# A change to a kernel

A Trainium2 kernel in Tile. Each change is traced through the code before it is run; then its result is given, and at the end why.

## The inputs

From the reference program:

~~~python
D_MODEL = 2048
BATCH = 1
SEQ = 256
DEPTH = 1
D_MIX = D_MODEL
RWKV_HEAD = 64
RWKV_WIDTH = D_MIX // 2
RWKV_HEADS = RWKV_WIDTH // RWKV_HEAD
DECAY_LORA = 64
AAA_LORA = 64
GATE_LORA = 160
GN_EPS = 64e-5
QK_NOPE = 128
QK_ROPE = 64
V_HEAD = 128
MLA_WIDTH = D_MIX - RWKV_WIDTH
MLA_HEADS = MLA_WIDTH // V_HEAD
Q_LORA = 512
KV_LORA = 512
ROPE_THETA = 10000.0
Q_BLOCK = 128
D_FF = 5632
CONV_W = 3
NORM_EPS = 1e-6
NEG_INF = -1e30
IN_SPLITS = (RWKV_WIDTH, RWKV_WIDTH, RWKV_WIDTH, DECAY_LORA, AAA_LORA, GATE_LORA,
             Q_LORA, KV_LORA, QK_ROPE)
D_IN = sum(IN_SPLITS)
RWKV_SHIFT_DIM = 3 * RWKV_WIDTH + DECAY_LORA + AAA_LORA + GATE_LORA
kernel_name = 'hybrid_rwkv7_mla_convglu'
~~~

The reference program's inputs, by name, type and shape:

~~~text
x: float32 [1, 256, 2048]
positions: int32 [1, 256]
attn_norm_g: float32 [1, 2048]
w_in: float32 [1, 2048, 4448]
rwkv_mu: float32 [1, 3360]
rwkv_w0: float32 [1, 1024]
rwkv_w2: float32 [1, 64, 1024]
rwkv_a0: float32 [1, 1024]
rwkv_a2: float32 [1, 64, 1024]
rwkv_g2: float32 [1, 160, 1024]
rwkv_k_k: float32 [1, 1024]
rwkv_k_a: float32 [1, 1024]
rwkv_r_k: float32 [1, 16, 64]
rwkv_gn_w: float32 [1, 1024]
rwkv_gn_b: float32 [1, 1024]
mla_q_norm_g: float32 [1, 512]
mla_w_uq: float32 [1, 512, 1536]
mla_kv_norm_g: float32 [1, 512]
mla_w_ukv: float32 [1, 512, 2048]
w_out: float32 [1, 2048, 2048]
ffn_norm_g: float32 [1, 2048]
ffn_w_gate: float32 [1, 2048, 5632]
ffn_w_up: float32 [1, 2048, 5632]
ffn_conv_w: float32 [1, 3, 5632]
ffn_conv_b: float32 [1, 5632]
ffn_w_down: float32 [1, 5632, 2048]
final_norm_g: float32 [2048]
~~~

## The kernel

This version passes the check below. Parts that the changes do not touch are left out, as marked.

~~~python
import math
from contextlib import ExitStack
import numpy as np
import concourse.bass as bass
import concourse.tile as tile
from concourse import mybir
from concourse._compat import with_exitstack
F32 = mybir.dt.float32
F32R = mybir.dt.float32r
BF16 = mybir.dt.bfloat16
I32 = mybir.dt.int32
AF = mybir.ActivationFunctionType
ALU = mybir.AluOpType
AX = mybir.AxisListType
P = 128
T = 256
DM = 2048
KT = DM // P
F = 5632
NFT = F // P
NIN = 35
EPS = 1e-6
GN_EPS = 64e-5
EXPH = math.exp(-0.5)
SC = 192.0 ** -0.5
MAGIC = 12582912.0
VOFF = {}
# ... lines 28 to 32 left out
NVEC = _o
C_ID, C_MK, C_CAUS, C_BLK, C_INVF, NCST = 0, 128, 256, 384, 386, 387
def _two_pi_parts():
    from fractions import Fraction
    tp = Fraction(314159265358979323846264338327950288419716939937510, 10 ** 50) * 2
    out = []
    for lsb in (9, 21, 33):
        c = Fraction(int(tp * 2 ** lsb), 2 ** lsb)
        out.append(float(c))
        tp -= c
    c3r = Fraction(out[2]) + tp
    return out[0], out[1], out[2], float(c3r), float(tp)
@with_exitstack
def hybrid_layer(ctx: ExitStack, tc: tile.TileContext, a: dict, out: bass.AP):
    nc = tc.nc
    V, S, PE = nc.vector, nc.scalar, nc.tensor
    PSUM = bass.MemoryType.PSUM
    sb = ctx.enter_context(tc.tile_pool(name="sb", bufs=1))
    ps = ctx.enter_context(tc.tile_pool(name="ps", bufs=1, space=PSUM))
    dr = ctx.enter_context(tc.tile_pool(name="dr", bufs=1, space=bass.MemoryType.DRAM))
    uid = [0]
    def nm(s):
        uid[0] += 1
        return f"{s}{uid[0]}"
    NT2, NAT, NS4, NRAW, NHI, NLO, NMM, NCH, NT1 = 3, 2, 21, 3, 3, 3, 3, 3, 7
    def s4(dt=F32, n="s4"):
        return sb.tile([P, 1024], dt, tag="s4", name=nm(n), bufs=NS4)
    def sv(n):
        return sb.tile([P, 1024], F32, tag="sv", name=nm(n), bufs=3)
    def a8(n, dt=F32R):
        return sb.tile([P, 8, T], dt, tag="a8", name=nm(n), bufs=4)
    def hl4(n):
        return a8(n).rearrange("p (k s) t -> p k s t", s=2)
    def t1(n, w=T, dt=F32):
        return sb.tile([P, 260], dt, tag="t1", name=nm(n), bufs=NT1)[:, :w]
    def t2(n, w=T, dt=F32):
        return sb.tile([P, 384], dt, tag="t2", name=nm(n), bufs=NT2)[:, :w]
    def st(n, w):
        return sb.tile([P, 32], F32, tag="st", name=nm(n), bufs=8)[:, :w]
    def mm(n="mm"):
        return ps.tile([P, 512], F32, tag="mm", name=nm(n), bufs=NMM)
    def ch(n="ch"):
        return ps.tile([P, 512], F32, tag="ch", name=nm(n), bufs=NCH)
    def at(n="at"):
        return ps.tile([P, 512], F32, tag="at", name=nm(n), bufs=NAT)
    def con(shape, n, dt=F32):
        return sb.tile(shape, dt, name=n, bufs=1)
# ... lines 80 to 83 left out
    pad2 = con([P, 8], "pad2")
    nc.gpsimd.memset(pad2, 0.0)
    vec = con([P, NVEC], "vec")
    cst = con([P, NCST], "cst")
    def vv(name, i, rows=slice(0, P)):
        return vec[rows, VOFF[name] + i:VOFF[name] + i + 1]
    ident = cst[:, C_ID:C_ID + P]
    gmask = cst[:, C_MK:C_MK + P]
    blk2 = cst[:, C_BLK:C_BLK + 2]
    nc.scalar.dma_start(vec, a["vec"])
    def piece(src, dst=None):
        raw = sb.tile([P, 1024], F32, tag="raw", name=nm("raw"), bufs=NRAW)
        last_w[0] = nc.sync.dma_start(raw, src).ins
        if dst is None:
            hi = sb.tile([P, 1024], F32R, tag="hi", name=nm("hi"), bufs=NHI)
            lo = sb.tile([P, 1024], F32R, tag="lo", name=nm("lo"), bufs=NLO)
        else:
            hi, lo = (dst.rearrange("p k t -> p (k t)")[:, q * 1024:(q + 1) * 1024] for q in range(2))
        S.copy(hi, raw)
        last_lo[0] = V.tensor_tensor(lo, raw, hi.bitcast(F32), ALU.subtract).ins
        return hi, lo
    def xsplit(g):
        raw = s4(n="xraw").rearrange("p (k t) -> p k t", k=4)
        nc.sync.dma_start(raw, xT[:, g * 4:(g + 1) * 4, :])
        for j in range(4):
            k = g * 4 + j
            h = xs_[g][:, j, 0, :]
            S.activation(h, raw[:, j, :], AF.Copy, scale=vv("ag", k))
            last_x[0] = V.scalar_tensor_tensor(xs_[g][:, j, 1, :], raw[:, j, :], vv("ag", k),
                                               h.bitcast(F32), ALU.mult, ALU.subtract).ins
        return raw
    last_w, last_lo, last_x = [None], [None], [None]
    pend = []
    def flush(every=False):
        now = [f for n, f in pend if n == 0 or every]
        pend[:] = [(n - 1, f) for n, f in pend if n > 0 and not every]
        for f in now:
            f()
    def prod_b(acc, pieces, act, kt0, n, first, last):
        hi, lo = pieces
        for j in range(n):
            PE.matmul(acc, hi[:, j * P:(j + 1) * P], act(kt0 + j), start=first and j == 0, stop=False,
                      skip_group_check=True)
        for j in range(n):
            PE.matmul(acc[:, :T], lo[:, j * P:(j + 1) * P], act(kt0 + j)[:, 0, :], start=False,
                      stop=last and j == n - 1, skip_group_check=True)
    def prod_c(acc, pieces, act, kt0, n, first, last):
        hi, lo = pieces
        acc = acc[:, :T]
        for j in range(n):
            for s in range(2):
                PE.matmul(acc, hi[:, j * P:(j + 1) * P], act(kt0 + j)[:, s, :], start=first and j == 0 and s == 0,
                          stop=False, skip_group_check=True)
        for j in range(n):
            PE.matmul(acc, lo[:, j * P:(j + 1) * P], act(kt0 + j)[:, 0, :], start=False,
                      stop=last and j == n - 1, skip_group_check=True)
    def joined(dst, acc, scale, rows=slice(0, P)):
        S.copy(dst, acc[rows, T:])
        V.tensor_tensor(dst, acc[rows, :T], dst, ALU.add)
        V.tensor_tensor(dst, dst, scale[rows], ALU.mult)
    def prod_a(accs, pieces, act_hi, act_lo, kt0, n, first, last, tbs=(0, 1)):
        hi, lo = pieces
        for j in range(n):
            wh, wl = hi[:, j * 512:(j + 1) * 512], lo[:, j * 512:(j + 1) * 512]
            for tb in tbs:
                ah = act_hi(kt0 + j)[:, tb * P:(tb + 1) * P]
                al = act_lo(kt0 + j)[:, tb * P:(tb + 1) * P]
                PE.matmul(accs[tb], ah, wh, start=first and j == 0, stop=False)
                PE.matmul(accs[tb], ah, wl, start=False, stop=False)
                PE.matmul(accs[tb], al, wh, start=False, stop=last and j == n - 1)
    x_hl = lambda k: xs_[k // 4][:, k % 4, :, :]
    def in_tile(i, pf=mm):
        acc = pf()
        for h in range(2):
            prod_c(acc, piece(a["win"][i, h]), x_hl, h * 8, 8, h == 0, h == 1)
        flush()
        return acc
    def rsqrt(src, scale, eps, w, eng=None, part=None):
        e = eng or nc.gpsimd
        m, y, t = st("rm", w), st("ry", w), st("rt", w)
        if part is None:
            e.tensor_scalar(m, src, 0.5 * scale, 0.5 * eps, ALU.mult, ALU.add)
        else:
            e.tensor_scalar(part, part, 0.5 * scale, 0.5 * eps, ALU.mult, ALU.add)
            e.tensor_scalar(m, src, 0.5 * scale, part, ALU.mult, ALU.add)
        e.tensor_scalar(y.bitcast(I32), m.bitcast(I32), -0.5, float(0x5f3759df - 2 ** 22 - 2 ** 31), ALU.mult, ALU.add)
        for _ in range(3):
            if e is V and w == 1:
                V.scalar_tensor_tensor(t, y, m, y, ALU.mult, ALU.mult)
            else:
                e.tensor_tensor(t, y, y, ALU.mult)
                e.tensor_tensor(t, t, m, ALU.mult)
            if e is V:
                V.scalar_tensor_tensor(y, t, -1.5, y, ALU.add, ALU.mult)
            else:
                e.tensor_scalar(t, t, -1.5, None, ALU.add)
                e.tensor_tensor(y, y, t, ALU.mult)
        return y
    def bcast(rs, dst, pf=ch, tf=t1):
        pb = pf("rsb")
        for tb in range(2):
            dg = tf("dg", P)
            V.tensor_scalar(dg, ident, rs[:, tb:tb + 1], None, ALU.mult)
            PE.matmul(pb[:, tb * P:(tb + 1) * P], ones, dg, start=True, stop=True)
        return V.tensor_copy(dst, pb[:, :T]).ins
    def sq_acc(pss, sq, first, last):
        for tb in range(2):
            PE.matmul(pss[tb][:, 0:2], sq[:, tb * P:(tb + 1) * P], ones[:, 0:2], start=first, stop=last)
    def sq_rs(pss, n):
        m = st("ssm", 2)
        for tb in range(2):
            V.tensor_copy(m[:, tb:tb + 1], pss[tb][:, 0:1])
        return rsqrt(m, 1.0 / n, EPS, 2)
    cosR = con([P, T], "cosR")
    sinR = con([P, T], "sinR")
    def rope_tables():
        rp = [t2("rp", 384) for _ in range(2)]
        rp = [u[:, q * 64:(q + 1) * 64] for u in rp for q in range(4)]
        posi = rp.pop().bitcast(I32)
        nc.gpsimd.dma_start(posi, a["pos"])
        c1, c2, c3, c3r, c4r = _two_pi_parts()
        tpi = 2.0 * math.pi
        ang, k0, kh, lo, w = rp[:5]
        with tc.issue_after(last_x[0]):
            V.tensor_copy(ang, posi)
        V.tensor_scalar(ang, ang, cst[:, C_INVF:C_INVF + 1], None, ALU.mult)
        def rnd(dst, src, scale):
            V.tensor_scalar(dst, src, scale, MAGIC, ALU.mult, ALU.add)
            V.tensor_scalar(dst, dst, MAGIC, None, ALU.subtract)
        def fms(k, c, x=ang, o=ang):
            V.scalar_tensor_tensor(o, k, -c, x, ALU.mult, ALU.add)
        e24, e12 = 2.0 ** 24, 2.0 ** 12
        rnd(k0, ang, 1.0 / (tpi * e24))
        fms(k0, c1 * e24)
        fms(k0, c2 * e24)
        rnd(kh, ang, 1.0 / (tpi * e12))
        fms(kh, c1 * e12)
        fms(kh, c2 * e12)
        fms(k0, c3 * e24)
        V.tensor_scalar(lo, kh, c3r * e12, None, ALU.mult)
        V.scalar_tensor_tensor(lo, k0, c4r * e24, lo, ALU.mult, ALU.add)
        V.tensor_tensor(w, ang, lo, ALU.subtract)
        rnd(w, w, 1.0 / tpi)
        fms(w, c1)
        fms(w, c2)
        V.tensor_tensor(ang, ang, lo, ALU.subtract)
        fms(w, c3r)
        V.tensor_scalar(ang, ang, 3.1415925, -3.1415925, ALU.min, ALU.max)
        sn, cn = rp[5:7]
        S.activation(sn, ang, AF.Sin)
        S.activation(cn, ang, AF.Sin, scale=0.5)
        S.activation(cn, cn, AF.Square)
        V.tensor_scalar(cn, cn, -2.0, 1.0, ALU.mult, ALU.add)
        for b in range(4):
            bs = slice(b * 32, b * 32 + 32)
            for r in range(4):
                ro = slice(r * 32, r * 32 + 32)
                nc.gpsimd.tensor_copy(cosR[ro, b * 64:(b + 1) * 64], cn[bs])
                if r % 2:
                    nc.gpsimd.tensor_copy(sinR[ro, b * 64:(b + 1) * 64], sn[bs])
                else:
                    nc.gpsimd.tensor_scalar(sinR[ro, b * 64:(b + 1) * 64], sn[bs], -1.0, None, ALU.mult)
    def sigmoid_(t, rows=slice(0, P)):
        S.activation(t[rows], t[rows], AF.Tanh, scale=0.5)
        V.tensor_scalar(t[rows], t[rows], 0.5, 0.5, ALU.mult, ALU.add)
# ... lines 249 to 251 left out
    S.activation(warm, ones[:, 0:2], AF.Sin)
    acc0 = [mm(), mm(), at()]
    pcs = {}
    wt0 = (0, 25, 26)
    ssx = st("ssx", 4)
    kacc = {}
    def sums(h):
        for tb in range(2):
            t, o = s4(n="xt"), h * 2 + tb
            nc.sync.dma_start(t, a["x"][tb * P:(tb + 1) * P, h * 1024:(h + 1) * 1024])
            S.activation(t, t, AF.Square, accum_out=ssx[:, o:o + 1])
    with tc.manual_schedule(engines={mybir.EngineType.SP}):
        for g in range(4):
# ... lines 265 to 267 left out
            if g % 2 == 0:
                for i in range(2):
                    pcs[i, g // 2] = piece(a["win"][wt0[i], g // 2])
            for i in range(2):
                hl = tuple(u[:, (g % 2) * 512:(g % 2 + 1) * 512] for u in pcs[i, g // 2])
                prod_c(acc0[i], hl, x_hl, g * 4, 4, g == 0, g == 3)
        for h in range(2):
            prod_c(acc0[2], piece(a["win"][26, h]), x_hl, h * 8, 8, h == 0, h == 1)
        sums(0)
        kacc[0] = in_tile(1)
        dve0 = last_lo[0]
        sums(1)
        kacc[1] = in_tile(2, ch)
        rope_tables()
        lora = s4(n="lora")
        nc.sync.dma_start(lora, a["lora"])
    rsB = sb.tile([P, T], F32, tag="rsB", name="rsB", bufs=1)
    V.tensor_tensor(ssx[:, 0:2], ssx[:, 0:2], ssx[:, 2:4], ALU.add)
    bcast(rsqrt(ssx[:, 0:2], 1.0 / DM, EPS, 2, V), rsB)
    om_mu = con([P, 27], "om_mu")
    nkk = con([P, 8], "nkk")
    hkk = con([P, 8], "hkk")
    hka = con([P, 8], "hka")
    om_ka = con([P, 8], "om_ka")
    hw0 = con([P, 16], "hw0")
    brk = con([P, 8, 2], "brk")
    with tc.issue_after(dve0):
        V.tensor_scalar(om_mu, vec[:, VOFF["mu"]:VOFF["mu"] + 27], -1.0, 1.0, ALU.mult, ALU.add)
        V.tensor_scalar(nkk, vec[:, VOFF["kk"]:VOFF["kk"] + 8], -1.0, None, ALU.mult)
        V.tensor_scalar(hkk, vec[:, VOFF["kk"]:VOFF["kk"] + 8], 0.5, None, ALU.mult)
# ... lines 298 to 302 left out
    cmb = con([P, 3 * P], "cmb", BF16)
    nc.gpsimd.memset(cmb[:, P:2 * P], 0.0)
    idb = con([P, P], "idb", BF16)
    with tc.issue_after(dve0):
        for b in (0, 2):
            V.tensor_copy(cmb[:, b * P:(b + 1) * P], cst[:, C_CAUS:C_CAUS + P])
        V.tensor_copy(idb, ident)
    cmask = t1("cmask")
    nc.gpsimd.memset(cmask, 1.0)
    nc.gpsimd.memset(cmask.rearrange("p (c t) -> p c t", t=64)[:, :, 0:1], 0.0)
    def shifted(acc, i, rows=slice(0, P), dst=None):
        h = t1("h", 257)
        nc.gpsimd.memset(h[rows, 0:1], 0.0)
        V.tensor_tensor(h[rows, 1:257], acc[rows, :T], rsB[rows], ALU.mult)
        o = t1("sh") if dst is None else dst
        S.activation(o[rows], h[rows, 1:257], AF.Copy, scale=om_mu[rows, i:i + 1])
        V.scalar_tensor_tensor(o[rows], h[rows, 0:256], vv("mu", i, rows), o[rows], ALU.mult, ALU.add)
        return o
    sg1 = con([P, T], "sg1")
    sg2 = con([P, T], "sg2")
    kpe = [con([P, T], f"kpe{h}") for h in range(2)]
    for h in range(2):
        nc.gpsimd.memset(kpe[h], 0.0)
    wa = shifted(acc0[0], 0)
    S.activation(wa[0:64], wa[0:64], AF.Tanh)
    shifted(acc0[1], 25, dst=sg1)
    sigmoid_(sg1)
    AR = [s4(n="AR").rearrange("p (g c s t) -> p g c s t", g=2, c=4, s=2) for _ in range(4)]
    BK = [s4(n="BK").rearrange("p (g c s t) -> p g c s t", g=2, c=4, s=2) for _ in range(4)]
    PC = con([P, 8, 4], "PC")
    def kv_(pp, g):
        return BK[pp][:, g, :, 0, :]
    def bv_(pp, g):
        return BK[pp][:, g, :, 1, :]
    def decay(pp):
        tw, ta, pi = (s4(n=u)[:, 0:2 * T] for u in ("tw", "ta", "pi"))
        pw, pa = ch("lw"), ch("la")
        for g in range(2):
            p = pp * 2 + g
            cs = slice(g * T, (g + 1) * T)
            for rows, dst in ((slice(0, 64), pw), (slice(64, 128), pa)):
                PE.matmul(dst[:, cs], lora[rows, p * P:(p + 1) * P], wa[rows], start=g == 0, stop=True,
                          skip_group_check=True)
        for g in range(2):
            p = pp * 2 + g
            cs = slice(g * T, (g + 1) * T)
            S.activation(tw[:, cs], pw[:, cs], AF.Tanh, bias=hw0[:, p:p + 1], scale=0.5)
            S.activation(ta[:, cs], pa[:, cs], AF.Tanh, bias=hw0[:, 8 + p:9 + p], scale=0.5)
        S.activation(tw, tw, AF.Copy, bias=0.5, scale=0.5)
# ... lines 352 to 354 left out
        S.activation(pi, tw, AF.Exp, scale=EXPH)
# ... lines 356 to 367 left out
    shifted(acc, 26, rows=slice(64, 96), dst=sg2)
# ... lines 369 to 377 left out
    DP = (0, 0, 2, 4)
    ssP = ch("ssP")
    for p in range(8):
        pp, g = p // 2, p % 2
# ... lines 382 to 388 left out
        S.activation(sq, k, AF.Square, scale=vv("kk", p))
        def key_ss(p=p, sq=sq):
            for w in range(2):
                PE.matmul(ssP[:, w * 16 + p * 2:w * 16 + p * 2 + 2], sq[:, w * P:(w + 1) * P], blk2,
                          start=True, stop=True)
# ... lines 394 to 401 left out
    def key_norms():
        mt0 = st("mt0", 32)
        for h in range(2):
            for r in range(2):
                V.tensor_scalar(mt0[h * 64:h * 64 + 64].rearrange("p (w r q) -> p w r q", w=2, r=2)[:, :, r, :],
                                ssP[r * 64:r * 64 + 64, 0:32].rearrange("p (w q h) -> p w q h", w=2, h=2)[:, :, :, h],
                                1e-24, None, ALU.max)
        V.reciprocal(mtok, mt0)
    def key_norms_p():
        pmt = ch("pmt")
        PE.transpose(pmt[0:32, 0:P], mtok, ident)
        for pb in range(4):
            V.tensor_copy(Mp[pb * 32:(pb + 1) * 32, :], pmt[0:32, pb * 32:(pb + 1) * 32])
# ... lines 415 to 417 left out
    dL = dr.tile([P, 32, 32], F32, name="dL")
# ... lines 419 to 421 left out
    for p in range(8):
        pp, g = p // 2, p % 2
# ... lines 424 to 431 left out
        def bonus(p=p, pr=pr):
            for w in range(2):
                PE.matmul(boP[:, w * 16 + p * 2:w * 16 + p * 2 + 2], pr[:, w * P:(w + 1) * P], brk[:, p, :],
                          start=True, stop=True)
        def gram(p=p, pp=pp):
# ... lines 437 to 463 left out
            for c in range(3):
                if pp == 0:
                    BKt.append(s4(n="BKt").rearrange("p (a t) -> p a t", a=8))
                pt = ch("pt")
                for gg in range(2):
                    PE.transpose(pt[:, gg * P:(gg + 1) * P],
                                 BK[pp][:, gg, c, :, :].rearrange("p s t -> p (s t)"), ident)
                S.copy(BKt[c][:, pp * 2:pp * 2 + 2, :], pt[:, 0:T].rearrange("p (a t) -> p a t", a=2))
        pend.append((0, bonus))
        if g == 1:
            pend.append((0, gram))
    def bonus_rows():
        for r in range(2):
            V.tensor_copy(bon[:, r * 32:r * 32 + 32], boP[r * 64:r * 64 + 64, 0:32])
    pend.append((0, bonus_rows))
    TT = con([P, 32, 64], "TT")
    T11 = []
    Lps = []
    def solve_load():
        Lps.append(sv("Lp").rearrange("p (i t) -> p i t", i=32))
        nc.gpsimd.dma_start(Lps[0], dL)
    def solve():
        Lp = Lps[0]
        Tq = sv("Tq").rearrange("p (s t) -> p s t", s=32)
        tm = t1("tm")
        nc.gpsimd.memset(Tq, 0.0)
        nc.gpsimd.memset(Tq.rearrange("p s t -> p (s t)")[:, 0:1024:33], 1.0)
        nc.gpsimd.memset(TT, 0.0)
        with tc.issue_after(last_lo[0]):
            V.tensor_tensor(Lp, Lp, Mp.unsqueeze(1).broadcast_to([P, 32, 32]), ALU.mult)
        for i in range(31):
            n, m = i + 1, 31 - i
            tv = tm[:, 0:n * m].rearrange("p (s t) -> p s t", s=n)
            V.tensor_tensor(tv, Tq[:, 0:n, i:i + 1].broadcast_to([P, n, m]),
                            Lp[:, i:i + 1, i + 1:32].broadcast_to([P, n, m]), ALU.mult)
            V.tensor_tensor(Tq[:, 0:n, i + 1:32], Tq[:, 0:n, i + 1:32], tv, ALU.add)
        dT = dr.tile([P, 32, 32], F32, name="dT")
        nc.gpsimd.dma_start(dT, Tq)
        tp = sv("tp").rearrange("p (s t) -> p s t", s=32)
        V.tensor_copy(tp, Tq.rearrange("p s t -> p t s"))
        dU = dr.tile([2, 32, 32, 32], F32, name="dU")
        for h in range(2):
            T11.append(sv("T11").rearrange("p (q s) -> p q s", q=32))
        for h in range(2):
            nc.gpsimd.dma_start(dU[h], tp[h * 64:h * 64 + 32])
        for h in range(2):
            nc.gpsimd.dma_start(T11[h][64:96], dU[h].rearrange("q s t -> s q t"))
        for h in range(2):
            for b in range(2):
                k0 = h * 64 + b * 32
                nc.gpsimd.dma_start(TT[k0:k0 + 32, :, b * 32:(b + 1) * 32], dT[k0:k0 + 32].rearrange("q s t -> s q t"))
    pend.append((0, solve_load))
    pend.append((1, solve))
    UV = [s4(n="UV").rearrange("p (e t) -> p e t", e=8) for _ in range(4)]
    for c in range(4):
        nc.gpsimd.memset(UV[c][64:128], 0.0)
    for pp in range(4):
        vt = []
        for g in range(2):
            vt.append(shifted(in_tile(17 + pp * 2 + g), 17 + pp * 2 + g))
        pt = ch("pv")
        for g in range(2):
            for w in range(2):
                PE.transpose(pt[:, (g * 2 + w) * P:(g * 2 + w + 1) * P], vt[g][:, w * P:(w + 1) * P], ident)
        ptv = pt.rearrange("p (g w t) -> p g w t", g=2, w=2)
        for w in range(2):
            for r in range(2):
                S.copy(UV[w * 2 + r][0:64, pp * 2:pp * 2 + 2, :], ptv[r * 64:r * 64 + 64, :, w, :])
    RT = sv("RT").rearrange("p (q s) -> p q s", q=32)
    def solve_r():
        for qh in range(2):
            pr_ = ch("pR")
            for q in range(16):
                qq = qh * 16 + q
                for h in range(2):
                    o0 = h * 64 + 32
                    PE.matmul(pr_[o0:o0 + 32, q * 32:(q + 1) * 32], G1[qq // 8][qq % 8 // 4][64:96, h * 4 + qq % 4, 32:64],
                              T11[h][64:96, qq, :], start=True, stop=True, tile_position=(64, o0))
            for h in range(2):
                o0 = h * 64 + 32
                V.tensor_tensor(RT[o0:o0 + 32, qh * 16:(qh + 1) * 16, :],
                                pr_[o0:o0 + 32].rearrange("p (q s) -> p q s", q=16),
                                mtok[o0:o0 + 32, qh * 16:(qh + 1) * 16].unsqueeze(2).broadcast_to([32, 16, 32]), ALU.mult)
    def solve_t():
        for qh in range(2):
            pr_ = ch("pT")
            for h in range(2):
                r0, o0 = h * 64 + 32, h * 64
                for q in range(16):
                    qq = qh * 16 + q
                    PE.matmul(pr_[o0:o0 + 32, q * 32:(q + 1) * 32], RT[r0:r0 + 32, qq, :],
                              TT[r0:r0 + 32, qq, 32:64], start=True, stop=True, tile_position=(r0, o0))
            for h in range(2):
                o0 = h * 64
                V.tensor_copy(TT[o0:o0 + 32, qh * 16:(qh + 1) * 16, 32:64],
                              pr_[o0:o0 + 32].rearrange("p (q s) -> p q s", q=16))
    yt = [sv("yt") for _ in range(2)]
    ST = [con([P, 4, P], f"ST{hf}") for hf in range(2)]
    for hf in range(2):
        nc.gpsimd.memset(ST[hf], 0.0)
    XB = [sb.tile([P, 512], F32, tag="xs", name=nm("XB"), bufs=2).rearrange("p (a t) -> p a t", a=4) for _ in range(2)]
    for hf in range(2):
        nc.gpsimd.memset(XB[hf], 0.0)
    HS = (slice(0, 64), slice(64, 128))
    ylast = [None] * 4
    def pairs(dst, hf, terms, first=True):
        for n, term in enumerate(terms):
            for a_ in range(4):
                p = hf * 4 + a_
                for h in range(2):
                    lhsT, rhs = term(p, a_, h)
                    PE.matmul(dst[HS[h], a_ * 64:(a_ + 1) * 64], lhsT, rhs,
                              start=first and n == 0 and a_ == 0, stop=True, skip_group_check=True)
    px, py = {}, {}
    def chunk_a(c):
        for hf in range(2):
            def state(s):
                return lambda p, a_, h: (AR[p // 2][:, p % 2, c, s, :], ST[hf][:, a_, HS[h]])
# ... lines 582 to 591 left out
    def chunk_b(c):
        for hf in range(2):
            pu = px[hf][:, 256:512]
            pairs(pu, hf, [lambda p, a_, h: (TT[:, c * 8 + p, :], XB[hf][:, a_, HS[h]])])
            for h in range(2):
                (S.copy if h else V.tensor_copy)(UV[c][64:128, hf * 4:hf * 4 + 4, HS[h]],
                                                 pu[HS[h]].rearrange("p (a v) -> p a v", a=4))
    def chunk_c(c):
        for hf in range(2):
            if c < 3:
                pS = ch("pS")
                pairs(pS, hf, [lambda p, a_, h: (BKt[c][:, p, HS[h]], UV[c][:, p, HS[h]])])
                for h in range(2):
                    hs = HS[h]
# ... lines 606 to 608 left out
                    if c > 0:
                        V.tensor_tensor(sv, pSv, sv, ALU.add)
                        V.tensor_tensor(sv, sv, pcb, ALU.mult)
                    else:
                        V.tensor_tensor(sv, pSv, pcb, ALU.mult)
        for hf in range(2):
            if c == 0:
                py[hf] = ch("py")
            pairs(py[hf], hf, [lambda p, a_, h: (G1[c][hf][:, h * 4 + a_, 64:128], UV[c][:, p, HS[h]])], c == 0)
            for h in range(2):
                yv = yt[c // 2][HS[c % 2], hf * 512:(hf + 1) * 512].rearrange("p (a h v) -> p a h v", a=4, h=2)
                ylast[c] = S.copy(yv[:, :, h, :], py[hf][HS[h], 0:256].rearrange("p (a v) -> p a v", a=4)).ins
    def gn_vec(w):
        y = yt[w]
        y3 = y.rearrange("p (h v) -> p h v", h=16)
        mu = st("gmu", 16)
        V.tensor_reduce(mu, y3, AX.X, ALU.add)
        V.tensor_scalar(mu, mu, 1.0 / 64, None, ALU.mult)
        V.tensor_tensor(y3, y3, mu.unsqueeze(2).broadcast_to([P, 16, 64]), ALU.subtract)
        sq = sv("gsq")
        S.activation(sq, y, AF.Square)
        va = st("gva", 16)
        V.tensor_reduce(va, sq.rearrange("p (h v) -> p h v", h=16), AX.X, ALU.add)
        rv = rsqrt(va, 1.0 / 64, GN_EPS, 16)
        V.tensor_tensor(y3, y3, rv.unsqueeze(2).broadcast_to([P, 16, 64]), ALU.mult)
        V.tensor_tensor(y, y, gnwb[0], ALU.mult)
        V.tensor_tensor(y, y, gnwb[1], ALU.add)
        bq = bon.rearrange("p (r w a h) -> p r w a h", r=2, w=2, h=2)
        for r in range(2):
            V.tensor_tensor(sq[HS[r]].rearrange("p (a h v) -> p a h v", a=8, h=2),
                            UV[w * 2 + r][0:64].rearrange("p a (h v) -> p a h v", h=2),
                            bq[:, r, w, :, :].unsqueeze(3).broadcast_to([64, 8, 2, 64]), ALU.mult)
        V.tensor_tensor(y, y, sq, ALU.add)
    def gn_gate(w):
        y = yt[w]
        for j in range(2):
            pg = ch("pgate")
            cs = slice(j * 512, (j + 1) * 512)
            PE.matmul(pg, sg1[:, w * P:(w + 1) * P], g2a[:, cs], start=True, stop=False)
            PE.matmul(pg, sg2[64:96, w * P:(w + 1) * P], g2b[64:96, cs], start=False, stop=True)
            V.tensor_tensor(y[:, cs], y[:, cs], pg, ALU.mult)
    def gn_out(w):
        y = yt[w]
        for j in range(2):
            pt = ch("pyT")
            for k in range(4):
                PE.transpose(pt[:, k * P:(k + 1) * P], y[:, (j * 4 + k) * P:(j * 4 + k + 1) * P], ident)
            hv = yhi[0][j][:, :, w * P:(w + 1) * P]
            pv = pt.rearrange("p (k t) -> p k t", k=4)
            S.copy(hv, pv)
            V.tensor_tensor(ylo[0][j][:, :, w * P:(w + 1) * P], pv, hv.bitcast(F32), ALU.subtract)
    cl, rrs = [], []
    css = [None, None]
    def latent_tile(x, j, gname):
        if j == 0:
            cl.append([s4(F32R, "cl").rearrange("p (k s t) -> p k s t", k=2, s=2) for _ in range(2)])
            css[x] = t2("css")
        i, acc = 27 + x * 4 + j, mm()
        prod_c(acc, piece(a["win"][i, 0]), x_hl, 0, 8, True, False)
        yield
        prod_c(acc, piece(a["win"][i, 1]), x_hl, 8, 8, False, True)
        cr, ssum = t2("cr"), css[x]
        V.tensor_tensor(cr, acc[:, :T], rsB, ALU.mult)
        if j == 0:
            S.activation(ssum, cr, AF.Square)
        else:
            sq = t2("csq")
            S.activation(sq, cr, AF.Square)
            V.tensor_tensor(ssum, ssum, sq, ALU.add)
        h_, l_ = (cl[x][j // 2][:, j % 2, q, :] for q in range(2))
        S.activation(h_, cr, AF.Copy, scale=vv(gname, j))
        V.scalar_tensor_tensor(l_, cr, vv(gname, j), h_.bitcast(F32), ALU.mult, ALU.subtract)
        yield
    def latent_rs(x, post):
        pss = mm("pss")
        for tb in range(2):
            PE.matmul(pss[:, tb * 2:tb * 2 + 2], css[x][:, tb * P:(tb + 1) * P], ones[:, 0:2], start=True, stop=True)
        m = st("ssm", 2)
        V.tensor_copy(m, pss[:, 0:4:2])
        rr = con([P, 2], f"rr{x}")
        V.tensor_scalar(rr, rsqrt(m, 1.0 / 512, EPS, 2), post, None, ALU.mult)
        rrs.append(rr)
    flush(True)
    for j in range(3):
        for _ in latent_tile(0, j, "qg"):
            pass
    rrB1 = con([P, T], "rrB1")
    qr = s4(n="qr").rearrange("p (h t) -> p h t", h=4)
    qs = sv("qs").rearrange("p (h t) -> p h t", h=4)
    qn, kn = a8("qn", F32), a8("kn", F32)
    vm = [s4(n="vm") for _ in range(2)]
    def y_hl(t, half, k):
        return t[1][:, k, :] if half else t[0][k // 4][:, k % 4, :]
    def up_b(src, i, x, dsts):
        pcs = piece(src[i])
        for j in range(2):
            acc = mm()
            prod_c(acc, (pcs[0][:, j * 512:(j + 1) * 512], pcs[1][:, j * 512:(j + 1) * 512]),
                   lambda k: cl[x][k // 2][:, k % 2, :, :], 0, 4, True, True)
            if x == 0:
                S.copy(dsts[j], acc[:, :T])
            else:
                V.tensor_tensor(dsts[j], acc[:, :T], rrB1, ALU.mult)
    def rope_q():
        for j in range(4):
            nc.gpsimd.dma_start(qs[j * 32:(j + 1) * 32], qr[(j ^ 1) * 32:(j ^ 1) * 32 + 32])
        V.tensor_tensor(qr, qr, cosR.unsqueeze(1).broadcast_to([P, 4, T]), ALU.mult)
        V.tensor_tensor(qs, qs, sinR.unsqueeze(1).broadcast_to([P, 4, T]), ALU.mult)
        V.tensor_tensor(qr, qr, qs, ALU.add)
    yhi = [[s4(F32R, "yhi").rearrange("p (k t) -> p k t", k=4) for _ in range(2)], a8("yhi")]
    ylo = [[s4(F32R, "ylo").rearrange("p (k t) -> p k t", k=4) for _ in range(2)], a8("ylo")]
    def up_v(cc):
        accs = [mm() for _ in range(2)]
        for i in range(2):
            prod_a(accs, piece(a["wuv"][cc, i]), lambda k: cl[1][k // 2][:, k % 2, 0, :],
                   lambda k: cl[1][k // 2][:, k % 2, 1, :],
                   i * 2, 2, i == 0, i == 1)
            if i == 0:
                yield
        for tb in range(2):
            S.activation(vm[tb][:, cc * 512:(cc + 1) * 512], accs[tb], AF.Copy, scale=rrs[1][:, tb:tb + 1])
        yield
    soft = {}
    def scores(h):
        psc = at("psc")
        pe_ = t2("pexp", 384)
        mx, sm = st("mx", 2), st("sm", 2)
        PE.matmul(psc[:, 0:3 * P], idb, cmb, start=True, stop=True)
        for qb in range(2):
            nk = (qb + 1) * P
            ks = slice(qb * P, qb * P + nk)
            qsl = slice(qb * P, (qb + 1) * P)
            PE.matmul(psc[:, ks], qn[:, h, qsl], kn[:, h, 0:nk], start=False, stop=True,
                      skip_group_check=True)
            PE.matmul(psc[:, ks], qr[:, h // 2, qsl], kpe[h % 2][:, 0:nk], start=False, stop=True,
                      skip_group_check=True)
        for qb in range(2):
            ks = slice(qb * P, qb * P + (qb + 1) * P)
            V.tensor_reduce(mx[:, qb:qb + 1], psc[:, ks], AX.X, ALU.max, negate=True)
        V.tensor_tensor(mx, mx, rrs[0], ALU.mult)
        for qb in range(2):
            ks = slice(qb * P, qb * P + (qb + 1) * P)
            S.activation(pe_[:, ks], psc[:, ks], AF.Exp, bias=mx[:, qb:qb + 1], scale=rrs[0][:, qb:qb + 1],
                         accum_out=sm[:, qb:qb + 1])
        V.reciprocal(sm, sm)
        for qb in range(2):
            ks = slice(qb * P, qb * P + (qb + 1) * P)
            V.tensor_scalar(pe_[:, ks], pe_[:, ks], sm[:, qb:qb + 1], None, ALU.mult)
        soft[h] = pe_
    def attend(h):
        pe_ = soft.pop(h)
        pT = sb.tile([P, 512], F32, tag="xs", name=nm("pT"), bufs=2)
        ptp = ch("ptp")
        for b in range(3):
            PE.transpose(ptp[:, b * P:(b + 1) * P], pe_[:, b * P:(b + 1) * P], ident)
        S.copy(pT[:, 0:3 * P], ptp[:, 0:3 * P])
        po = ch("po")[:, :T]
        PE.matmul(po, vm[0][:, h * P:(h + 1) * P], pT[:, 0:T], start=True, stop=False)
        PE.matmul(po[:, P:T], vm[1][:, h * P:(h + 1) * P], pT[:, T:T + P], start=False, stop=True)
        S.copy(yhi[1][:, h, :], po)
        V.tensor_tensor(ylo[1][:, h, :], po, yhi[1][:, h, :].bitcast(F32), ALU.subtract)
    def all_units():
        yield from latent_tile(0, 3, "qg")
        for j in range(4):
            yield from latent_tile(1, j, "kvg")
            if j == 0:
                latent_rs(0, SC)
        up_b(a["wuq"], 4, 0, [qr[:, j, :] for j in range(2)])
        yield
        latent_rs(1, 1.0)
        up_b(a["wuq"], 5, 0, [qr[:, 2 + j, :] for j in range(2)])
        rope_q()
        yield
        up_b(a["wuq"], 0, 0, [qn[:, j, :] for j in range(2)])
        yield
        bcast(rrs[1], rrB1, mm, t2)
        up_b(a["wuk"], 0, 1, [kn[:, j, :] for j in range(2)])
        yield
        yield from up_v(0)
        for i in range(1, 4):
            for src, x, d in (("wuq", 0, qn), ("wuk", 1, kn)):
                up_b(a[src], i, x, [d[:, i * 2 + j, :] for j in range(2)])
                yield
            if i == 1:
                yield from up_v(1)
    units = all_units()
    def unit(n=1):
        for _ in range(n):
            next(units)
    with tc.manual_schedule(engines={mybir.EngineType.PE}):
        solve_r()
        unit(2)
        solve_t()
        chunk_a(0)
        unit(2)
        chunk_b(0)
        unit()
        chunk_c(0)
        for c in range(1, 4):
            unit()
            chunk_a(c)
            unit()
            chunk_b(c)
            unit()
            chunk_c(c)
        g2a = s4(n="g2a")
        g2b = s4(n="g2b")
        gnwb = [s4(n=n) for n in ("gnw", "gnb")]
        with tc.issue_after(ylast[1]):
            for t, n in zip(gnwb, ("gnw", "gnb")):
                nc.scalar.dma_start(t, a[n].broadcast_to([P, 1024]))
            nc.scalar.dma_start(g2a, a["g2"][0:P])
            nc.scalar.dma_start(g2b[64:96], a["g2"][P:160])
        gn_vec(0)
        gn_vec(1)
        unit(2)
        scores(0)
        unit()
        scores(1)
        attend(0)
        gn_gate(0)
        unit()
        gn_out(0)
        attend(1)
        scores(2)
        unit()
        scores(3)
        attend(2)
        unit()
        attend(3)
        unit(2)
        gn_gate(1)
        scores(4)
        unit()
        scores(5)
        attend(4)
        gn_out(1)
        unit()
        attend(5)
        scores(6)
        assert next(units, None) is None
    x1 = []
    def load_x1(c):
        t = s4(n="x1").rearrange("p (b n) -> p b n", b=2)
        with tc.issue_after(last_w[0]):
            nc.sync.dma_start(t, a["x"][:, c * 512:(c + 1) * 512].rearrange("(b p) n -> p b n", p=P))
        x1.append(t)
    ssf = st("ssf", 8)
    for half in (1, 0):
        if half == 0:
            zs = [hl4("z") for _ in range(4)]
        for c in range(4):
            accs = [mm() for _ in range(2)]
            for i in range(4):
                if half == 1 and i == 2:
                    load_x1(c)
                if half == 1 and c == 0 and i in (1, 2, 3):
                    (scores(7), attend(6)) if i == 1 else attend(7) if i == 3 else None
                prod_a(accs, piece(a["wout"][half, c, i]), lambda k: y_hl(yhi, half, k),
                       lambda k: y_hl(ylo, half, k), i * 2, 2, i == 0, i == 3)
            for tb in range(2):
                V.tensor_tensor(x1[c][:, tb, :], x1[c][:, tb, :], accs[tb], ALU.add)
            if half == 0:
                for tb in range(2):
                    scr = sb.tile([P, 512], F32, tag="xs", name=nm("scr"), bufs=2)
                    S.activation(scr, x1[c][:, tb, :], AF.Square, accum_out=ssf[:, tb * 4 + c:tb * 4 + c + 1])
                for j in range(2):
                    pt = ch("pxT").rearrange("p (k t) -> p k t", k=2)
                    for k in range(2):
                        for tb in range(2):
                            o = (j * 2 + k) * P
                            PE.transpose(pt[:, k, tb * P:(tb + 1) * P], x1[c][:, tb, o:o + P], ident)
                    for k in range(2):
                        kt = c * 4 + j * 2 + k
                        hv = zs[c][:, j * 2 + k, 0, :]
                        S.activation(hv, pt[:, k, :], AF.Copy, scale=vv("fg", kt))
                        V.scalar_tensor_tensor(zs[c][:, j * 2 + k, 1, :], pt[:, k, :], vv("fg", kt),
                                               hv.bitcast(F32), ALU.mult, ALU.subtract)
    ss2 = st("ss2f", 2)
    V.tensor_reduce(ss2, ssf.rearrange("p (b c) -> p b c", b=2), AX.X, ALU.add)
    rs2B = sb.tile([P, T], F32, tag="rsB", name="rs2B", bufs=1)
    bcast(rsqrt(ss2, 1.0 / DM, EPS, 2), rs2B)
    z_hl = lambda k: zs[k // 4][:, k % 4, :, :]
    fgb = [None, None]
    ssn = st("ssn", 8)
    def final(tb):
        part = st("part", 1)
        V.tensor_reduce(part, ssn[:, tb * 4:tb * 4 + 3], AX.X, ALU.add)
        rs3 = rsqrt(ssn[:, tb * 4 + 3:tb * 4 + 4], 1.0 / DM, EPS, 1, V, part)
        for c in (3, 0, 1, 2):
            xc = x1[c][:, tb, :]
            if c == 3:
                V.scalar_tensor_tensor(xc, xc, rs3, fgb[1][:, 512:1024], ALU.mult, ALU.mult)
            elif c == 1:
                V.tensor_scalar(xc, xc, rs3, None, ALU.mult)
            else:
                S.activation(xc, xc, AF.Copy, scale=rs3)
            nc.sync.dma_start(out[tb * P:(tb + 1) * P, c * 512:(c + 1) * 512], xc)
    f0 = 0
    for blk, nf in enumerate((24, 20)):
        hh = [s4(F32R, "hh").rearrange("p (k t) -> p k t", k=4) for _ in range(nf // 4)]
        hl = [s4(F32R, "hl").rearrange("p (k t) -> p k t", k=4) for _ in range(nf // 4)]
        for fi in range(nf):
            f = f0 + fi
            accs = []
            for gu in range(2):
                acc = mm()
                for h in range(2):
                    prod_b(acc, piece(a["wgu"][f, gu, h]), z_hl, h * 8, 8, h == 0, h == 1)
# ... lines 918 to 940 left out
        held = []
        for c in range(4):
# ... lines 943 to 948 left out
            for tb in range(2):
# ... lines 950 to 957 left out
                scr = sb.tile([P, 512], F32, tag="xs", name=nm("scr"), bufs=2)
# ... lines 959 to 964 left out
def _consts():
# ... lines 966 to 976 left out
    c[:, C_INVF] = np.tile(inv, 4)
    return c
def pack(inp):
# ... lines 980 to 986 left out
    R, K_, V_ = w[:, 0:1024], w[:, 1024:2048], w[:, 2048:3072]
    W_, A_, G_ = w[:, 3072:3136], w[:, 3136:3200], w[:, 3200:3360]
    CQ, CKV, KPE = w[:, 3360:3872], w[:, 3872:4384], w[:, 4384:4448]
    cols = np.concatenate([W_, A_, K_, R, V_, G_[:, :128], KPE, G_[:, 128:], z(DM, 32), CQ, CKV], 1)
    o["win"] = cols.reshape(2, 8, P, NIN, P).transpose(3, 0, 2, 1, 4).reshape(NIN, 2, P, 1024)
    mu = f["rwkv_mu"][0]
# ... lines 993 to 1003 left out
    def btiles(m):
        n = m.shape[1] // P
        return m.reshape(4, P, n // 2, 2, P).transpose(2, 1, 3, 0, 4).reshape(n // 2, P, 1024)
# ... lines 1007 to 1010 left out
    def atiles(m):
        k, n = m.shape[0] // P, m.shape[1] // 512
        return m.reshape(k // 2, 2, P, n, 512).transpose(3, 0, 2, 1, 4).reshape(n, k // 2, P, 1024)
    o["wuv"] = atiles(ukv[:, :, 128:].reshape(512, 1024))
    o["wout"] = np.stack([atiles(f["w_out"][0][i * 1024:(i + 1) * 1024]) for i in range(2)])
# ... lines 1016 to 1021 left out
def kernel(**inputs):
# ... lines 1023 to 1026 left out
    for name, arr in pack(inputs).items():
        arrays[f"in_{name}"] = arr
        aps[name] = nc.dram_tensor(f"in_{name}", arr.shape, mybir.dt.from_np(arr.dtype), kind="ExternalInput").ap()
    out = nc.dram_tensor("out_0", (T, DM), F32, kind="ExternalOutput").ap()
# ... lines 1031 to 1035 left out
~~~

## The check

Each version is built for the chip and then run in the instruction-level simulator with its race detector on. The run must end, and the outputs must be finite and agree with the reference within bounds. A version can fail by a data race, a semaphore race, a deadlock, NaN or inf, wrong values, a read of memory that it has not written, or a refusal by the build. The simulator fills memory that was never written with NaN and refuses most reads of bytes that still belong to an earlier tile. Tile gives a tile its slot at its first write; tiles of one tag take their slots in the order in which the code first writes them, while other ready work may be reordered; a deadlock over slots is found when the kernel is built.

## Change 1, to the kernel above

~~~diff
--- before.py
+++ after.py
@@ -112,7 +112,7 @@
             last_x[0] = V.scalar_tensor_tensor(xs_[g][:, j, 1, :], raw[:, j, :], vv("ag", k),
                                                h.bitcast(F32), ALU.mult, ALU.subtract).ins
         return raw
-    last_w, last_lo, last_x = [None], [None], [None]
+    last_w, last_lo, last_x, last_sh = [None], [None], [None], [None]
     pend = []
     def flush(every=False):
         now = [f for n, f in pend if n == 0 or every]
@@ -278,6 +278,7 @@
         dve0 = last_lo[0]
         sums(1)
         kacc[1] = in_tile(2, ch)
+        kacc[2] = in_tile(3, at)
         rope_tables()
         lora = s4(n="lora")
         nc.sync.dma_start(lora, a["lora"])
@@ -316,7 +317,8 @@
         V.tensor_tensor(h[rows, 1:257], acc[rows, :T], rsB[rows], ALU.mult)
         o = t1("sh") if dst is None else dst
         S.activation(o[rows], h[rows, 1:257], AF.Copy, scale=om_mu[rows, i:i + 1])
-        V.scalar_tensor_tensor(o[rows], h[rows, 0:256], vv("mu", i, rows), o[rows], ALU.mult, ALU.add)
+        last_sh[0] = V.scalar_tensor_tensor(o[rows], h[rows, 0:256], vv("mu", i, rows), o[rows],
+                                            ALU.mult, ALU.add).ins
         return o
     sg1 = con([P, T], "sg1")
     sg2 = con([P, T], "sg2")
@@ -489,7 +491,7 @@
         nc.gpsimd.memset(Tq, 0.0)
         nc.gpsimd.memset(Tq.rearrange("p s t -> p (s t)")[:, 0:1024:33], 1.0)
         nc.gpsimd.memset(TT, 0.0)
-        with tc.issue_after(last_lo[0]):
+        with tc.issue_after(last_sh[0]):
             V.tensor_tensor(Lp, Lp, Mp.unsqueeze(1).broadcast_to([P, 32, 32]), ALU.mult)
         for i in range(31):
             n, m = i + 1, 31 - i
@@ -497,23 +499,25 @@
             V.tensor_tensor(tv, Tq[:, 0:n, i:i + 1].broadcast_to([P, n, m]),
                             Lp[:, i:i + 1, i + 1:32].broadcast_to([P, n, m]), ALU.mult)
             V.tensor_tensor(Tq[:, 0:n, i + 1:32], Tq[:, 0:n, i + 1:32], tv, ALU.add)
-        dT = dr.tile([P, 32, 32], F32, name="dT")
-        nc.gpsimd.dma_start(dT, Tq)
         tp = sv("tp").rearrange("p (s t) -> p s t", s=32)
         V.tensor_copy(tp, Tq.rearrange("p s t -> p t s"))
         dU = dr.tile([2, 32, 32, 32], F32, name="dU")
+        dT = dr.tile([P, 32, 32], F32, name="dT")
         for h in range(2):
             T11.append(sv("T11").rearrange("p (q s) -> p q s", q=32))
         for h in range(2):
-            nc.gpsimd.dma_start(dU[h], tp[h * 64:h * 64 + 32])
+            du = nc.gpsimd.dma_start(dU[h], tp[h * 64:h * 64 + 32]).ins
+        with tc.issue_after(du):
+            nc.gpsimd.dma_start(dT, Tq)
         for h in range(2):
-            nc.gpsimd.dma_start(T11[h][64:96], dU[h].rearrange("q s t -> s q t"))
-        for h in range(2):
-            for b in range(2):
-                k0 = h * 64 + b * 32
-                nc.gpsimd.dma_start(TT[k0:k0 + 32, :, b * 32:(b + 1) * 32], dT[k0:k0 + 32].rearrange("q s t -> s q t"))
+            t11 = nc.gpsimd.dma_start(T11[h][64:96], dU[h].rearrange("q s t -> s q t")).ins
+        with tc.issue_after(t11):
+            for h in range(2):
+                for b in range(2):
+                    k0 = h * 64 + b * 32
+                    nc.gpsimd.dma_start(TT[k0:k0 + 32, :, b * 32:(b + 1) * 32],
+                                        dT[k0:k0 + 32].rearrange("q s t -> s q t"))
     pend.append((0, solve_load))
-    pend.append((1, solve))
     UV = [s4(n="UV").rearrange("p (e t) -> p e t", e=8) for _ in range(4)]
     for c in range(4):
         nc.gpsimd.memset(UV[c][64:128], 0.0)
@@ -521,6 +525,8 @@
         vt = []
         for g in range(2):
             vt.append(shifted(in_tile(17 + pp * 2 + g), 17 + pp * 2 + g))
+            if pp == 0 and g == 0:
+                solve()
         pt = ch("pv")
         for g in range(2):
             for w in range(2):
@@ -629,7 +635,7 @@
         S.activation(sq, y, AF.Square)
         va = st("gva", 16)
         V.tensor_reduce(va, sq.rearrange("p (h v) -> p h v", h=16), AX.X, ALU.add)
-        rv = rsqrt(va, 1.0 / 64, GN_EPS, 16)
+        rv = rsqrt(va, 1.0 / 64, GN_EPS, 16, V)
         V.tensor_tensor(y3, y3, rv.unsqueeze(2).broadcast_to([P, 16, 64]), ALU.mult)
         V.tensor_tensor(y, y, gnwb[0], ALU.mult)
         V.tensor_tensor(y, y, gnwb[1], ALU.add)
@@ -689,9 +695,6 @@
         V.tensor_scalar(rr, rsqrt(m, 1.0 / 512, EPS, 2), post, None, ALU.mult)
         rrs.append(rr)
     flush(True)
-    for j in range(3):
-        for _ in latent_tile(0, j, "qg"):
-            pass
     rrB1 = con([P, T], "rrB1")
     qr = s4(n="qr").rearrange("p (h t) -> p h t", h=4)
     qs = sv("qs").rearrange("p (h t) -> p h t", h=4)
@@ -755,20 +758,25 @@
             ks = slice(qb * P, qb * P + (qb + 1) * P)
             V.tensor_scalar(pe_[:, ks], pe_[:, ks], sm[:, qb:qb + 1], None, ALU.mult)
         soft[h] = pe_
-    def attend(h):
+    pTs = {}
+    def attend_t(h):
         pe_ = soft.pop(h)
         pT = sb.tile([P, 512], F32, tag="xs", name=nm("pT"), bufs=2)
         ptp = ch("ptp")
         for b in range(3):
             PE.transpose(ptp[:, b * P:(b + 1) * P], pe_[:, b * P:(b + 1) * P], ident)
         S.copy(pT[:, 0:3 * P], ptp[:, 0:3 * P])
+        pTs[h] = pT
+    def attend(h):
+        pT = pTs.pop(h)
         po = ch("po")[:, :T]
         PE.matmul(po, vm[0][:, h * P:(h + 1) * P], pT[:, 0:T], start=True, stop=False)
         PE.matmul(po[:, P:T], vm[1][:, h * P:(h + 1) * P], pT[:, T:T + P], start=False, stop=True)
         S.copy(yhi[1][:, h, :], po)
         V.tensor_tensor(ylo[1][:, h, :], po, yhi[1][:, h, :].bitcast(F32), ALU.subtract)
     def all_units():
-        yield from latent_tile(0, 3, "qg")
+        for j in range(4):
+            yield from latent_tile(0, j, "qg")
         for j in range(4):
             yield from latent_tile(1, j, "kvg")
             if j == 0:
@@ -791,11 +799,28 @@
                 yield
             if i == 1:
                 yield from up_v(1)
+    x1, oacc = [], {}
+    def load_x1(c):
+        t = s4(n="x1").rearrange("p (b n) -> p b n", b=2)
+        with tc.issue_after(last_w[0]):
+            nc.sync.dma_start(t, a["x"][:, c * 512:(c + 1) * 512].rearrange("(b p) n -> p b n", p=P))
+        x1.append(t)
+    def out_piece(half, c, i):
+        if i == 0:
+            oacc[c] = [mm() for _ in range(2)]
+        if half == 1 and i == 2:
+            load_x1(c)
+        prod_a(oacc[c], piece(a["wout"][half, c, i]), lambda k: y_hl(yhi, half, k),
+               lambda k: y_hl(ylo, half, k), i * 2, 2, i == 0, i == 3)
+        if i == 3:
+            for tb in range(2):
+                V.tensor_tensor(x1[c][:, tb, :], x1[c][:, tb, :], oacc[c][tb], ALU.add)
     units = all_units()
     def unit(n=1):
         for _ in range(n):
             next(units)
     with tc.manual_schedule(engines={mybir.EngineType.PE}):
+        unit(6)
         solve_r()
         unit(2)
         solve_t()
@@ -819,71 +844,68 @@
                 nc.scalar.dma_start(t, a[n].broadcast_to([P, 1024]))
             nc.scalar.dma_start(g2a, a["g2"][0:P])
             nc.scalar.dma_start(g2b[64:96], a["g2"][P:160])
+        def step(h, last=False):
+            attend_t(h)
+            if h < 7:
+                scores(h + 1)
+            attend(h)
+        scores(0)
+        unit(2)
+        step(0)
+        unit(2)
+        attend_t(1)
+        unit()
+        scores(2)
+        attend(1)
+        unit()
+        step(2)
         gn_vec(0)
-        gn_vec(1)
         unit(2)
-        scores(0)
+        attend_t(3)
         unit()
-        scores(1)
-        attend(0)
+        scores(4)
+        attend(3)
         gn_gate(0)
         unit()
+        step(4)
+        assert next(units, None) is None
+        out_piece(1, 0, 0)
+        step(5)
+        out_piece(1, 0, 1)
+        step(6)
+        gn_vec(1)
+        out_piece(1, 0, 2)
+        attend_t(7)
         gn_out(0)
-        attend(1)
-        scores(2)
-        unit()
-        scores(3)
-        attend(2)
-        unit()
-        attend(3)
-        unit(2)
-        gn_gate(1)
-        scores(4)
-        unit()
-        scores(5)
-        attend(4)
-        gn_out(1)
-        unit()
-        attend(5)
-        scores(6)
-        assert next(units, None) is None
-    x1 = []
-    def load_x1(c):
-        t = s4(n="x1").rearrange("p (b n) -> p b n", b=2)
-        with tc.issue_after(last_w[0]):
-            nc.sync.dma_start(t, a["x"][:, c * 512:(c + 1) * 512].rearrange("(b p) n -> p b n", p=P))
-        x1.append(t)
+        attend(7)
+        out_piece(1, 0, 3)
+        for c in range(1, 4):
+            for i in range(4):
+                out_piece(1, c, i)
+            if c == 1:
+                gn_gate(1)
+            if c == 2:
+                gn_out(1)
     ssf = st("ssf", 8)
-    for half in (1, 0):
-        if half == 0:
-            zs = [hl4("z") for _ in range(4)]
-        for c in range(4):
-            accs = [mm() for _ in range(2)]
-            for i in range(4):
-                if half == 1 and i == 2:
-                    load_x1(c)
-                if half == 1 and c == 0 and i in (1, 2, 3):
-                    (scores(7), attend(6)) if i == 1 else attend(7) if i == 3 else None
-                prod_a(accs, piece(a["wout"][half, c, i]), lambda k: y_hl(yhi, half, k),
-                       lambda k: y_hl(ylo, half, k), i * 2, 2, i == 0, i == 3)
-            for tb in range(2):
-                V.tensor_tensor(x1[c][:, tb, :], x1[c][:, tb, :], accs[tb], ALU.add)
-            if half == 0:
+    zs = [hl4("z") for _ in range(4)]
+    for c in range(4):
+        for i in range(4):
+            out_piece(0, c, i)
+        for tb in range(2):
+            scr = sb.tile([P, 512], F32, tag="xs", name=nm("scr"), bufs=2)
+            S.activation(scr, x1[c][:, tb, :], AF.Square, accum_out=ssf[:, tb * 4 + c:tb * 4 + c + 1])
+        for j in range(2):
+            pt = ch("pxT").rearrange("p (k t) -> p k t", k=2)
+            for k in range(2):
                 for tb in range(2):
-                    scr = sb.tile([P, 512], F32, tag="xs", name=nm("scr"), bufs=2)
-                    S.activation(scr, x1[c][:, tb, :], AF.Square, accum_out=ssf[:, tb * 4 + c:tb * 4 + c + 1])
-                for j in range(2):
-                    pt = ch("pxT").rearrange("p (k t) -> p k t", k=2)
-                    for k in range(2):
-                        for tb in range(2):
-                            o = (j * 2 + k) * P
-                            PE.transpose(pt[:, k, tb * P:(tb + 1) * P], x1[c][:, tb, o:o + P], ident)
-                    for k in range(2):
-                        kt = c * 4 + j * 2 + k
-                        hv = zs[c][:, j * 2 + k, 0, :]
-                        S.activation(hv, pt[:, k, :], AF.Copy, scale=vv("fg", kt))
-                        V.scalar_tensor_tensor(zs[c][:, j * 2 + k, 1, :], pt[:, k, :], vv("fg", kt),
-                                               hv.bitcast(F32), ALU.mult, ALU.subtract)
+                    o = (j * 2 + k) * P
+                    PE.transpose(pt[:, k, tb * P:(tb + 1) * P], x1[c][:, tb, o:o + P], ident)
+            for k in range(2):
+                kt = c * 4 + j * 2 + k
+                hv = zs[c][:, j * 2 + k, 0, :]
+                S.activation(hv, pt[:, k, :], AF.Copy, scale=vv("fg", kt))
+                V.scalar_tensor_tensor(zs[c][:, j * 2 + k, 1, :], pt[:, k, :], vv("fg", kt),
+                                       hv.bitcast(F32), ALU.mult, ALU.subtract)
     ss2 = st("ss2f", 2)
     V.tensor_reduce(ss2, ssf.rearrange("p (b c) -> p b c", b=2), AX.X, ALU.add)
     rs2B = sb.tile([P, T], F32, tag="rsB", name="rs2B", bufs=1)
~~~

### Trace

**Step 1, hunks in order.**
- `last_sh` list added; no memory.
- `kacc[2] = in_tile(3, at)`: third key product, tag "at" (2 banks), pieces through raw/hi/lo.
- `shifted` records its last VectorE instruction.
- `solve` is ordered after `last_sh[0]`.
- The `dT` store moves behind the `dU` stores; the `TT` loads go behind the `T11` loads (tags sv, dT, dU).
- `solve` leaves `pend` and is called in the value loop.
- `gn_vec` passes `V` to `rsqrt` (tag st, w=16).
- Three latent tiles move into the PE manual block (mm, t2, s4).
- `attend` splits into `attend_t` and `attend` (xs, ch).
- `out_piece` and `load_x1` move up; half 1 of the output product joins the PE manual block (mm, s4).
- Half 0 becomes its own loop.

**Step 2, `kacc[2]`.** Is tile index 3 the right one? `kacc[0] = in_tile(1)` and `kacc[1] = in_tile(2, ch)` set the pattern 1+p, so p=2 gives 3. Banks: `acc0` takes two mm and one at, `kacc[0]` the third mm, `kacc[1]` one ch, `kacc[2]` the second at. No bank is shared. `prod_c` starts with `start=first and j == 0 and s == 0`, so its first matmul clears the bits of its own bank. The `flush()` inside finds `pend` empty. The reader of `kacc` lies in lines left out. If that reader takes index 2, one flush fewer happens and the squares for p=0, 1 stay live longer; their t1 use cannot be totalled. `key_ss` needs only its own square and `ssP`, with `start=True` at disjoint columns, so a later flush does not make it depend on a later tile in the printed lines.

**Step 3, calling `solve`.** Is `Lps[0]` there? `pend.append((0, solve_load))` is at count 0, so the first flush, inside `in_tile(17)`, runs it after the earlier entries. Then `shifted(…, 17)` sets `last_sh[0]`, and `solve()` runs at pp=0, g=0. `Lps[0]` exists and `last_sh[0]` is an instruction on VectorE, the engine of the ordered multiply. The t1 order stays h17, sh17, tm, h18, sh18: formerly `solve` ran in the flush within `in_tile(18)`, before `shifted(18)`. The multiply no longer waits for a subtraction of tile 18's pieces, and needs only `Lp` and `Mp`.

**Step 4, sv slots and the DMA order.** With three slots: Lp, Tq, tp fill them; `T11[0]` can take Lp's, `T11[1]` Tq's, `RT` tp's. Could the late `dT` store read an overwritten Tq, or wait for `T11[1]`? The code order is dU[0], dU[1], `nc.gpsimd.dma_start(dT, Tq)`, then T11[0], T11[1]. The store is a reader of Tq, so Tq is released only after it. The store waits for `du`, which needs tp, which needs Tq's last update; none of these needs T11. The TT loads follow `t11` and also read `dT`, so Tile's RAW wait covers them. The Trainium skill's page "DMA: Bandwidth & Descriptors" says two DMAs on one queue are not ordered in completion; here the order of data comes from the tracked dependencies on dT and dU, with `issue_after` only adding issue order. No cycle, no race. T11 rows 64 to 96 are the only ones read.

**Step 5, `rsqrt` on V with w=16.** The branch `if e is V and w == 1` is not taken, so t = y·y, t = t·m. Then `V.scalar_tensor_tensor(y, t, -1.5, y, ALU.add, ALU.mult)` gives (t−1.5)·y, the same as the GpSimd pair. The sign flips three times in either path. All operands are fp32 or int32 views in SBUF, and `bcast(rsqrt(ssx…, 2, V))` exercises the same integer instruction.

**Step 6, unit count.** Yields: latents x=0 8, x=1 8 (16), wuq4 17, wuq5 and rope 18, wuq0 19, wuk0 20, `up_v(0)` 21–22, wuq1 23, wuk1 24, `up_v(1)` 25–26, i=2 27–28, i=3 29–30. Consumption: 6, then 2, 2, 1 gives 11; three chunks of 3 give 20; then 2 (22), 2 (24), 1 (25), 1 (26), 2 (28), 1 (29), 1 (30). The assert then finds the generator finished.

**Step 7, is each head read after its write?** `scores(0)` follows unit 20 (qn, kn heads 0, 1; qr from 18; both `rrs`). `step(0)` does attend_t(0), scores(1), attend(0), and vm columns 0–511 are complete at 22. `scores(2)` follows 25 (heads 2, 3 by 24), and `scores(3)` is in `step(2)`. `scores(4)` follows 29 (heads 4, 5 by 28). `attend(4)` in `step(4)` reads vm from `up_v(1)`, finished at 26. Scores 5, 6, 7 come in steps 4, 5, 6; heads 6, 7 are done at 30. Each `pTs.pop` follows its `attend_t`, 7 included.

**Step 8, `out_piece(1, 0, i)`.** i=0 reads k=0, 1; i=1 reads 2, 3; i=2 reads 4, 5, with head 5 attended in `step(5)`; i=3 reads 6, 7 after `attend(7)`. `x1[0]` is loaded at i=2, before the add at i=3. Half 0 reads `yhi[0]` and `ylo[0]`: `gn_out(0)` runs before `attend(7)`, `gn_out(1)` after c=2. `gn_gate(1)` follows `gn_vec(1)`, and both precede `gn_out(1)`.

**Step 9, can slots deadlock?**
- mm: `oacc[0]` holds two across steps 5 to 7, where only at and ch tiles are taken; no unit remains. For c=1 the third slot is free, and the second tile waits for the add into `x1[0]`, which needs only its load.
- xs: the XB tiles end with `chunk_b(3)`; then one pT lives at a time.
- t2: css[0] ends in unit 11, css[1] in 18; at most cr, css and one other beside it. Then pexp lives one at a time, each transposed before the next scores.
- ch: `gn_gate(0)` takes two, released by VectorE after `gn_vec(0)`, which waits for ACT's Square and the gnw/gnb loads. Neither needs a later PE instruction.
- sv: yt0, yt1, then qs after `RT`; gsq after `rope_q` and its readers in scores do not touch qs.

**Step 10, s4.** `x1[0]` is now first written before `yhi[0]` and `ylo[0]`. At that point gnw, gnb, g2a, g2b, four UV, two vm and qr are counted as live, though in code order some have had their last read: at most 11. Adding x1[0] and the four y tiles makes, by this count, at most 16 of 21. The others join after gnw, gnb and UV can go. So the x1 load on SP does not block the weights behind it.

**Step 11, a8 and half 0.** `zs` needs four slots held by qn, kn, `yhi[1]`, `ylo[1]`; the scores and half 1 end before the first z write. `ssf` is first written after that too, and all readers stay below.

**Step 12, forecast.** No fault follows from the printed lines. The riskiest new access is the late `dT` read of Tq, whose slot T11 can take; that Tq is released only after `nc.gpsimd.dma_start(dT, Tq)` closes it. What remains open is the unseen reader of `kacc`. The version is expected to pass.

Verdict before the run: it passes the check (chance of passing: 85 in 100).

### Result

The version passed the check. It also gave the right result on a Trainium2 chip.

## Why change 1 passed

A near version deadlocked:

~~~text
DeadlockException: Deadlock detected!
Tile mm655_4627 (needed by I-4637, InstMatmult from kernel.py::151) is waiting for a slot of tag 'mm' of pool 'ps' (bufs=3); all of that tag's slots are held by mm620_4478, mm621_4479, mm654_4626.
Tile hi668_4693 (needed by I-4695, InstTensorCopy from kernel.py::102) is waiting for a slot of tag 'hi' of pool 'sb' (bufs=3); all of that tag's slots are held by hi657_4630, hi661_4653, hi664_4673.
Tile raw680_4757 (needed by I-4758, InstDMACopy from kernel.py::96) is waiting for a slot of tag 'raw' of pool 'sb' (bufs=3); all of that tag's slots are held by raw667_4691, raw670_4709, raw677_4739.
[cut]
~~~

From that version to this one:

~~~diff
--- before.py
+++ after.py
@@ -870,5 +870,4 @@
         step(4)
         assert next(units, None) is None
-        gn_out(0)
         out_piece(1, 0, 0)
         step(5)
@@ -878,9 +877,9 @@
         out_piece(1, 0, 2)
         attend_t(7)
-        out_piece(1, 1, 0)
+        gn_out(0)
         attend(7)
         out_piece(1, 0, 3)
         for c in range(1, 4):
-            for i in range(1 if c == 1 else 0, 4):
+            for i in range(4):
                 out_piece(1, c, i)
             if c == 1:
~~~

The place most easily broken is tag "mm", with `NMM` = 3. `out_piece` takes two accumulators at i == 0 and adds them into `x1[c]` only at i == 3. In this version `out_piece(1, 0, 3)` stands before the loop that first calls `out_piece(1, 1, 0)`. The second accumulator of c = 1 can therefore wait for `oacc[0]`: the matmuls that finish it are already earlier on PE, and VectorE's add then releases it.

The near version had `out_piece(1, 1, 0)` between `attend_t(7)` and `attend(7)`. Its message says mm655_4627, needed by an `InstMatmult`, waits while mm620_4478, mm621_4479 and mm654_4626 hold all three slots. The name counter identifies them: if mm620 and mm621 are `oacc[0]`, the 32 names that the near version's code draws from there to `out_piece(1, 1, 0)` make `oacc[1]` exactly mm654 and mm655. The moved `gn_out(0)` takes no mm tile. Under `tc.manual_schedule(engines={mybir.EngineType.PE})` the blocked matmul stood ahead of `out_piece(1, 0, 3)`, which alone lets `oacc[0]` be added and released. By the same count hi668 belongs to `out_piece(1, 1, 2)` and raw680 to `out_piece(1, 2, 1)`: later weight pieces backing up behind it.

The rule comes from the code (slot count, PE order) and the message. The near version produced no program, so nothing reached a chip; this version also gave the right result on one.

The trace in hindsight. The forecast was right. Step 9's mm line decided it: c=1 begins after `oacc[0]` is finished. One phrase there is false: the add "needs only its load". The add also reads `oacc[0]`, so it needs the matmuls through `out_piece(1, 0, 3)`; their place earlier on PE is what closes the case. Step 12 named the late `dT` read as riskiest, while the near run broke on mm. Recounted and sound: 30 units, and in code order at most 11 then 16 of 21 s4 slots. Step 2 left the reader of `kacc` open because its lines are left out; the result settles that doubt.

To carry over. When accumulation groups are reordered under a manual PE schedule, count the live accumulators against the tag's slots, and check that every matmul needed to finish and release the older group stands earlier on PE than the matmul that waits for the slot.
